# A change to a kernel

A Trainium2 kernel in raw Bass. Each change is traced through the code before it is run; then its result is given, and at the end why.

## The inputs

From the reference program:

~~~python
D_MODEL = 2048
BATCH = 1
SEQ = 256
DEPTH = 1
DEC_BATCH = 8
DEC_SEQ = 8
PAST_LEN = 2048
PAGE_SIZE = 128
N_META = 16
MIX_WIDTH = D_MODEL
GLA_WIDTH = MIX_WIDTH // 2
GLA_HEADS = 4
GLA_DV = GLA_WIDTH // GLA_HEADS
GLA_DK = GLA_DV // 2
GLA_KEY_WIDTH = GLA_HEADS * GLA_DK
GLA_RANK = 16
GLA_GATE_NORM = 16.0
GLA_CHUNK = 64
S5_WIDTH = MIX_WIDTH - GLA_WIDTH
S5_GROUP = 16
S5_GROUPS = S5_WIDTH // S5_GROUP
S5_STATE = 64
N_GROUPS = 4
EXPERTS_PER_GROUP = 8
N_EXPERTS = N_GROUPS * EXPERTS_PER_GROUP
EXPERT_HIDDEN = D_MODEL // 4
TOP_K = 2
EXPERT_BLOCK = 128
EPS = 1e-6
IN_COLS = 2 * GLA_KEY_WIDTH + 2 * GLA_WIDTH + GLA_RANK + S5_WIDTH
kernel_name = 'hymba_gla_s5_hmoe_step'
~~~

The reference program's inputs, by name, type and shape:

~~~text
x_prompt: float32 [1, 256, 2048]
x_sample: float32 [8, 8, 2048]
state_gla: float32 [1, 8, 4, 128, 256]
state_s5_re: float32 [1, 8, 64, 64]
state_s5_im: float32 [1, 8, 64, 64]
meta: float32 [16, 2048]
g_mix: float32 [1, 2048]
w_in: float32 [1, 2048, 4112]
w_gk2: float32 [1, 16, 512]
b_gk: float32 [1, 512]
g_gla: float32 [1, 4, 256]
lam_re: float32 [1, 64, 64]
lam_im: float32 [1, 64, 64]
log_dt: float32 [1, 64]
s5_b_re: float32 [1, 64, 64, 16]
s5_b_im: float32 [1, 64, 64, 16]
s5_c_re: float32 [1, 64, 16, 64]
s5_c_im: float32 [1, 64, 16, 64]
d_skip: float32 [1, 64, 16]
w_glu: float32 [1, 1024, 1024]
b_glu: float32 [1, 1024]
w_out: float32 [1, 2048, 2048]
g_ffn: float32 [1, 2048]
w_rg: float32 [1, 2048, 4]
b_rg: float32 [1, 4]
w_re: float32 [1, 4, 2048, 8]
b_re: float32 [1, 4, 8]
w_gate: float32 [1, 32, 2048, 512]
w_up: float32 [1, 32, 2048, 512]
w_down: float32 [1, 32, 512, 2048]
g_final: float32 [2048]
~~~

## The kernel

This version passes the check below. Parts that the changes do not touch are left out, as marked.

~~~python
import math
from contextlib import ExitStack
import concourse.bass as bass
from concourse import mybir
F32 = mybir.dt.float32
I32 = mybir.dt.int32
U32 = mybir.dt.uint32
BF16 = mybir.dt.bfloat16
ALU = mybir.AluOpType
ACT = mybir.ActivationFunctionType
AX = mybir.AxisListType
D = 2048
KT = D // 128
# ... lines 14 to 32 left out
SPC = CL // DSEQ
NG, EPG, NE, HID = 4, 8, 32, 512
CAP = 32
EPR = 4
SLOTS = EPR * CAP
NA = 2 * TO
NOVF = (NA - 1) // (CAP + 1)
NROUND = NE // EPR
GPAD = 8
NL = GPAD + NE
NOP = (NOVF + EPR - 1) // EPR
EPS = 1e-6
# ... lines 45 to 50 left out
NO_ROW = 4096
# ... lines 52 to 94 left out
def build(nc, A):
    ctx = ExitStack()
    with ctx:
# ... lines 98 to 100 left out
        ps = ctx.enter_context(nc.psum_tensor("ps", [128, 8, 512], F32))
# ... lines 102 to 130 left out
        xr = arena[0:XT_ROWS, at_v:at_v + 3 * D].rearrange("p (t d) -> p t d", t=3)
# ... lines 132 to 146 left out
        Psel = r.take(3, SLOTS)
        slot = r.take(SLOTS)
# ... lines 149 to 151 left out
        fold, slotL = r.take(128), r.take(128)
        Psel2 = Region(arena, r.at, 384).take(3, SLOTS)
        hsel, gfinX = r.take(512), r.take(512)
        xrow0 = Region(arena, at_c + D, D).take(D)
        yq = Region(arena, at_c + D, 512).take(512)
        xcol, wrow, wq, rowf, rowc = r.take(1), r.take(1), r.take(1), r.take(1), r.take(1)
        row_p, row_s = r.take(1).bitcast(I32), r.take(1).bitcast(I32)
        ssq, slotq, slot3 = r.take(4), r.take(1), r.take(1)
        fold2, x4h = r.take(2, CAP), r.take(EPR)
        r = Region(arena, at_b + D, SIZE_B - D)
        xT = r.take(KT, SLOTS)
        GUs = r.take(HID)
        Hs = r.take(4, CAP)
        HT = r.take(4, CAP)
        xrow = r.take(D)
        diag = Region(arena, r.at - D, D).take(3, 4, 128)
# ... lines 168 to 170 left out
        Os = r.take(D)
        slotB, ewtB = r.take(2, TO), r.take(2, TO)
        Wh, Wsel = r.take(2, TO), r.take(TO)
        row_scale, tok = r.take(128), r.take(3, 2)
# ... lines 175 to 196 left out
        S = r.take(H, DV)
# ... lines 198 to 213 left out
        hrow = Region(arena, at_d, 6144).take(3, D)
        hn = Region(arena, at_d + 6144, 6144).take(3, D)
# ... lines 216 to 237 left out
        gfin = Region(arena, at_x2, 2688).take(D)
        xT2 = Region(arena, at_x2, 2688).take(KT, SLOTS)
        next_first = [arena[:, at_x2:at_x2 + 2048], xrow]
        Wsel3 = Region(arena, at_x2 + D, 640).take(TO)
        Os3 = xrow[:, 0:512]
        hlT = Region(arena, at_x2, 2688).take(6, 128)
        r = Region(arena, at_x2 + D, 640)
# ... lines 245 to 252 left out
        ovexp = r.take(EPR * NOP).bitcast(I32)
        novf = r.take(1).bitcast(I32)
        ssum = r.take(16)
# ... lines 256 to 258 left out
        sloti = r.take(SLOTS).bitcast(I32)
        r = Region(arena, at_b + D + 2 * TO, KT * SLOTS - 2 * TO)
# ... lines 261 to 271 left out
        logT = Region(arena, at_b + D, 2 * TO).take(2, TO, parts=NL)
        r = Region(arena, at_b + D + KT * SLOTS, HID + 4 * CAP + 4 * CAP)
        ovcmp = r.take(EPR * NOP, NE)
        ovf = r.take(EPR * NOP)
# ... lines 276 to 360 left out
        weights_used = sem("weights_used")
# ... lines 362 to 368 left out
        gu_copied = sem("gu_copied")
        gu_turned = sem("gu_turned")
        silu_ready = sem("silu_ready")
        hid_ready = sem("hid_ready")
# ... lines 373 to 378 left out
        last_added = sem("last_added")
# ... lines 380 to 382 left out
        fin_ss = [sem(f"fin_ss{t}") for t in range(3)]
        fin_rstd = [sem(f"fin_rstd{t}") for t in range(3)]
# ... lines 385 to 388 left out
        wq_ready = sem("wq_ready")
        rowf_ready = sem("rowf_ready")
# ... lines 391 to 401 left out
        TR = [128, 128, 64]
# ... lines 403 to 414 left out
        hn_rows = nc.dram_tensor("hn_rows", (TO, D), F32, kind="Internal").ap()
        def gate_up(i):
            return ps[:, 1, 256 * (i % 2):256 * (i % 2) + 256].rearrange("p (k x t) -> p k x t", k=4, x=2)
# ... lines 418 to 421 left out
        def _(sp):
# ... lines 423 to 491 left out
            def expert_weights(e, first, pieces, fine=False):
                step = 1 if fine else 2
                for j in pieces[::step]:
# ... lines 495 to 501 left out
                    if first is not None:
                        sp.wait_ge(weights_used, 12 * first + (used - 12))
# ... lines 504 to 558 left out
            with sp.Fori(3, NE - EPR) as e:
                expert_weights(e, e, range(12))
            with sp.If(n_over > 0):
                with sp.Fori(0, NOP) as o:
                    for i in range(EPR):
                        e = sp.value_load(ovexp[0:1, bass.ds(EPR * o + i, 1)], min_val=0, max_val=NE - 1)
                        expert_weights(e, EPR * o + (NE - EPR + i), range(12))
                sp.nop()
            for i in range(EPR):
                order = [0, 2, 1, 3, 4, 6, 5, 7, 8, 9, 10, 11] if i == EPR - 1 else range(12)
                expert_weights(NE - EPR + i, EPR * n_over + (NE - EPR + i), order, i == EPR - 1)
            outs = [A["y_prompt"][0, 0:128, :], A["y_prompt"][0, 128:256, :], A["y_sample"].rearrange("b t d -> (b t) d")]
            for t in range(3):
                sp.wait_ge(fin_ready, t + 1)
                sp.dma_start(outs[t], hn[0:TR[t], t, :]).then_inc(y_stored, 16)
            sp.wait_ge(y_scattered, 32)
        @block.gpsimd
        def _(pool):
# ... lines 577 to 774 left out
            st(gp.memset(ssum, 1.0))
            st(gp.iota(sloti, pattern=[[1, SLOTS]], base=0, channel_multiplier=0))
            st(gp.iota(slotpi, pattern=[[0, 1]], base=0, channel_multiplier=1))
            st(gp.iota(toki, pattern=[[-128, 3]], base=NO_ROW, channel_multiplier=-1))
# ... lines 779 to 787 left out
            st(gp.tensor_copy(tok[:, :, 0], toki))
            st.sync()
            pool.sem_inc(rconst, 1)
            for x in range(2):
                st(gp.tensor_tensor(fold2[:, x], ident[:, 2 * CAP * x:2 * CAP * x + CAP],
                                    ident[:, 2 * CAP * x + CAP:2 * CAP * x + 2 * CAP], ALU.add))
            st(gp.tensor_copy(slotL.rearrange("p (x s) -> p x s", x=4), bc(sloti[:, SLOTS - CAP:SLOTS].unsqueeze(1), 1, 4)))
            st(gp.tensor_scalar(slotq, slotp, float(SLOTS * (NROUND - 1)), None, ALU.add))
            st(gp.tensor_tensor(x4h, hmask, iota32[:, 0:EPR], ALU.mult))
            st.sync()
            st(gp.tensor_scalar(slotL, slotL, float(SLOTS * (NROUND - 1)), None, ALU.add))
            st(gp.tensor_tensor(fold.rearrange("p (x s) -> p x s", x=4), bc(fold2[:, 0:1], 1, 4), bc(fold2[:, 1:2], 1, 4),
# ... lines 800 to 804 left out
            st(gp.tensor_scalar(slot3, xcol, -float(CAP), float(2 * CAP), ALU.mult, ALU.add))
# ... lines 806 to 812 left out
            for x in range(4):
                pool.dma_start(gfinX[CAP * x:CAP * x + CAP], A["g_final"][512 * x:512 * x + 512]
                               .rearrange("(a d) -> a d", a=1).broadcast_to([CAP, 512])).then_inc(gains_loaded, 16)
# ... lines 816 to 841 left out
        def _(act):
# ... lines 843 to 849 left out
            def load_table(func):
                st.sync()
                st(sc.activation(warm, ident[0:1, 0:1], func))
            load_table(ACT.Exp)
# ... lines 854 to 858 left out
            load_table(ACT.Sqrt)
            def square(t):
# ... lines 861 to 863 left out
                ejunk = arena[0:XT_ROWS, D * (t % 2):D * (t % 2) + D]
                sc.activation(ejunk, xr[:, t, :], ACT.Square, accum_out=xss[0:XT_ROWS, t:t + 1]).then_inc(xn_sq, 1)
            def root(t):
                act.wait_ge(xn_rstd, 2 * t + 1)
                sc.activation(xss[0:XT_ROWS, t:t + 1], xss[0:XT_ROWS, t:t + 1], ACT.Sqrt).then_inc(xn_sqrt, 1)
# ... lines 869 to 871 left out
            load_table(ACT.Exp)
# ... lines 873 to 994 left out
            for p in range(len(TILES)):
# ... lines 996 to 1018 left out
                if TILES[p] == ("glu", 5):
                    act.wait_ge(o_sqrt, 1)
                    sc.activation(gss[:, 0:NCH - 1], gss[:, 0:NCH - 1], ACT.Sqrt).then_inc(o_sqrt, 1)
# ... lines 1022 to 1035 left out
            load_table(ACT.Sqrt)
            act.wait_ge(stores, 6 * 16)
            for i in range(8):
                for t in range(3):
# ... lines 1040 to 1042 left out
                    sc.activation(hjunk[0:TR[t]], hrow[0:TR[t], t, 256 * i:256 * i + 256], ACT.Square,
                                  accum_out=ssp[0:TR[t], t, i:i + 1]).then_inc(h_ss, 1)
# ... lines 1045 to 1050 left out
            sc.activation(hss[:, 0:3], hss[:, 0:3], ACT.Sqrt).then_inc(h_rstd, 1)
            def scale_h(t):
                sc.activation(hn[0:TR[t], t, :], hrow[0:TR[t], t, :], ACT.Copy, scale=tok[0:TR[t], t, 1:2])\
                  .then_inc(hn_ready, 1)
            load_table(ACT.Exp)
            for i in range(2):
                act.wait_ge(ex_in, i + 1)
                x_ = (x4.rearrange("p t g -> p (t g)"), x1.rearrange("p t g -> p (t g)"))[i]
                sc.activation(x_, x_, ACT.Exp).then_inc(ex_out, 1)
            def expert(m, i, inputs, last=False, ending=False):
                n = EPR * m + i
                if isinstance(n, int) and n == 0:
                    act.wait_ge(small_done, 1)
                act.wait_ge(gu_turned, n + 1)
                sc.activation(Hs, gate_up(i)[:, :, 0, :], ACT.Silu).then_inc(silu_ready, 1)
                if last:
                    return
                first = isinstance(m, int) and m == 0
                if first and i == 0:
                    return
                act.wait_ge(weights_used, 12 * (n + 1))
                if ending:
                    sc.activation(Os3[0:64], ps[0:64, 6, :], ACT.Copy).then_inc(out_a, 2)
                    return
                if not first:
                    act.wait_ge(sc_done, 6 * m)
                for i_ in (0, 1) if first and i == 1 else (i,):
                    for x in range(2):
                        sc.activation(Os[CAP * i_:CAP * i_ + CAP, 512 * x:512 * x + 512],
                                      ps[CAP * x:CAP * x + CAP, 6 + i_ % 2, :], ACT.Copy).then_inc(out_a, 1)
# ... lines 1081 to 1084 left out
            load_table(ACT.Silu)
            expert(0, 0, 0)
            expert(0, 1, None)
            act.wait_ge(h_rstd, 3)
            for t in range(3):
                scale_h(t)
            expert(0, 2, None)
            expert(0, 3, 1)
            n_over = act.value_load(novf[0:1, 0:1], min_val=0, max_val=NOP)
            with act.Fori(1, NROUND - 1) as m:
                expert(m, 0, None)
                expert(m, 1, None)
                expert(m, 2, None)
                expert(m, 3, m + 1)
            with act.If(n_over > 0):
                with act.Fori(0, NOP) as o:
                    expert(o + (NROUND - 1), 0, o + (NROUND - 1))
                    for i in range(1, EPR):
                        expert(o + (NROUND - 1), i, None)
                act.nop()
            def token_root(t):
                act.wait_ge(last_added, 2 * (t + 1))
                sc.activation(hn[0:TR[t], t, :], hrow[0:TR[t], t, :], ACT.Square, accum_out=ssum[0:TR[t], 8 + t:9 + t])\
                  .then_inc(fin_rstd[t], 1)
                act.wait_ge(fin_ss[t], 1)
                sc.activation(ssum[0:TR[t], 8 + t:9 + t], ssum[0:TR[t], 8 + t:9 + t], ACT.Sqrt).then_inc(fin_rstd[t], 1)
            m_last = n_over + (NROUND - 1)
            expert(m_last, 0, m_last)
            copy_gains((0, 1, 2, 3))
            expert(m_last, 1, None)
            expert(m_last, 2, None, False, True)
            load_table(ACT.Sqrt)
# ... lines 1117 to 1126 stand in the diff
            act.wait_ge(yq_root, 1)
            sc.activation(ssq[:, 1:2], ssq[:, 1:2], ACT.Sqrt).then_inc(yq_root, 1)
        @block.vector
        def _(dve):
            ve = nc.vector
            st = Steps(dve, dve_steps)
            def mean(t):
                v = xss[0:XT_ROWS, t:t + 1]
                dve.wait_ge(xn_sq, t + 1)
                ve.tensor_scalar(v, v, 1.0 / D, EPS, ALU.mult, ALU.add).then_inc(xn_rstd, 1)
            def inverse(t):
                dve.wait_ge(xn_sqrt, t + 1)
                ve.reciprocal(rstd_x[0:XT_ROWS, t, :], bc(xss[0:XT_ROWS, t:t + 1], 1, 128)).then_inc(xn_rstd, 1)
            def part(n):
                t, g = n // 4, n % 4
                dve.wait_ge(xn_turned, n + 1)
                ve.tensor_tensor(xnT[:, 4 * g:4 * g + 4, XT_ROWS * t:XT_ROWS * t + XT_ROWS],
                                 ps[:, XB[n % 4], 0:4 * XT_ROWS].rearrange("p (k t) -> p k t", k=4),
                                 bc(gmix[:, 4 * g:4 * g + 4].unsqueeze(2), 2, XT_ROWS), ALU.mult).then_inc(xn_ready, 1)
            def normalise(g):
                if g < 3:
                    dve.wait_ge(raw_read, g + 1)
                else:
                    dve.wait_ge(proj_done, 1)
                x = xnT[:, 4 * g:4 * g + 4, :]
                ve.tensor_tensor(x, x, bc(rstd_row.unsqueeze(1), 1, 4), ALU.mult).then_inc(xn_ready, 1)
            dve.wait_ge(ldt_loaded, 16)
            ve.tensor_copy(ldt_x, bc(ldt_ld.unsqueeze(2), 2, P)).then_inc(ldt_spread, 1)
            dve.wait_ge(arg_ready, 1)
            ve.reciprocal(pr(RDEN), pr(DEN)).then_inc(dt_ready, 1)
            dve.wait_ge(gmix_loaded, 16)
            for t in range(3):
# ... lines 1159 to 1412 left out
            ve.tensor_scalar(g10, g10, 1.0 / DV, EPS, ALU.mult, ALU.add).then_inc(o_sqrt, 1)
# ... lines 1414 to 1442 left out
            for t in range(3):
                st(ve.tensor_reduce(hss[0:TR[t], t:t + 1], ssp[0:TR[t], t, :], AX.X, ALU.add))
            st.sync()
            ve.tensor_scalar(hss[:, 0:3], hss[:, 0:3], 1.0 / D, EPS, ALU.mult, ALU.add).then_inc(h_rstd, 1)
# ... lines 1447 to 1449 left out
            ve.reciprocal(tok[:, :, 1], hss[:, 0:3]).then_inc(h_rstd, 1)
# ... lines 1451 to 1457 left out
            for t in range(3):
                rr = slice(0, TR[t])
                st(ve.scalar_tensor_tensor(out=Lg[rr, t, :], in0=ps[rr, 4, NL * t:NL * t + NL], scalar=tok[rr, t, 1:2],
# ... lines 1461 to 1495 left out
            st(ve.tensor_scalar(u2[2], u2[0], CAP - 0.5, None, ALU.is_ge))
            st(ve.scalar_tensor_tensor(out=u2[3], in0=eid, scalar=float(CAP), in1=u2[0], op0=ALU.mult, op1=ALU.add))
            st.sync()
            st(ve.scalar_tensor_tensor(out=u2[4], in0=u2[2], scalar=float(NO_ROW), in1=u2[3], op0=ALU.mult, op1=ALU.add))
# ... lines 1500 to 1502 left out
            for t in range(3):
                dve.wait_ge(p_half, t + 1)
                ve.scalar_tensor_tensor(out=Psel[:, t], in0=slot, scalar=u2[4][:, t, 1:2], in1=Psel2[:, t],
# ... lines 1506 to 1508 left out
            st(ve.tensor_scalar(t32[0], cnt, 1.0, 1.0 / CAP, ALU.max, ALU.mult))
            st.sync()
            st(ve.tensor_scalar(t32[1], t32[0], -(CAP + 1) / (2.0 * CAP), MAGIC, ALU.add, ALU.add))
# ... lines 1512 to 1523 left out
            ve.tensor_scalar(rowid, ps[:, 1, 0:1], -1.0, float(NO_ROW), ALU.mult, ALU.add).then_inc(row_known, 1)
# ... lines 1525 to 1536 left out
            st(ve.tensor_scalar(u2[1], u2[1], float(NE - 1), float(CAP), ALU.add, ALU.mult))
# ... lines 1538 to 1544 left out
            st(ve.tensor_tensor(ovcmp[0:1], bc(ovc[0:1, :].unsqueeze(1), 1, EPR * NOP),
                                bc(iota32[0:1, 0:EPR * NOP].unsqueeze(2), 2, NE), ALU.is_le))
# ... lines 1547 to 1556 left out
            def to_diagonals():
                for t in range(3):
                    for k in range(4):
                        src = (destf, ewt)[k // 2][0:TR[t], t, k % 2:k % 2 + 1]
                        ve.tensor_scalar(diag[0:TR[t], t, k, 0:TR[t]], ident[0:TR[t], 0:TR[t]], src, None, ALU.mult)\
# ... lines 1562 to 1566 left out
            def way_back(m, column=slotp):
# ... lines 1568 to 1571 left out
                    dve.wait_ge(sc_done, 6 * m)
                else:
                    dve.wait_ge(whalf, m)
                    ve.tensor_scalar(slotp, slotp, float(SLOTS), None, ALU.add).then_inc(wstep, 1)
                    dve.wait_ge(wstep, m)
                    dve.wait_ge(wsel_ready, m)
                    dve.wait_ge(sc_done, 6 * m)
                ve.scalar_tensor_tensor(out=Wh, in0=slotB, scalar=column, in1=ewtB, op0=ALU.is_equal, op1=ALU.mult)\
                    .then_inc(whalf, 1)
                dve.wait_ge(whalf, m + 1)
                ve.tensor_tensor(Wsel, Wh[:, 0], Wh[:, 1], ALU.add).then_inc(wsel_ready, 1)
            def add_part(m, i, last=False):
                t, j = i // 2, i % 2
                b_ = 4 - 2 * j
                dve.wait_ge(sc_done, 6 * m + i + (7 if last else 1))
                d_ = hrow[0:TR[t], t, 1024 * j:1024 * j + 1024]
                ve.tensor_tensor(d_, d_, ps[0:TR[t], b_:b_ + 2, :].rearrange("p b c -> p (b c)"), ALU.add)\
                    .then_inc(last_added if last else sc_added, 1)
            def expert(m, i, inputs, ahead=None, sel=None, column=slotp, ending=False):
                n, first = EPR * m + i, isinstance(m, int) and m == 0
                back, start, late = i == 0 and not first, first and not i, first and i == 1
                if i == 0 and inputs is not None:
                    x_parts(inputs, xT if first else xT2)
                    if sel is not None and not start:
                        select(sel)
                if back:
                    if ahead is not None:
                        name_row(ahead)
                    add_part(m - 1, 0)
                    add_part(m - 1, 1)
                if ending:
                    for x in range(4):
# ... lines 1604 to 1612 stand in the diff
                    add_part(m - 1, 2)
                    add_part(m - 1, 3)
                if i and inputs is not None:
                    x_parts(inputs)
                dve.wait_ge(silu_ready, n + 1)
                ve.tensor_tensor(HT, Hs, gate_up(i)[:, :, 1, :], ALU.mult)\
                    .then_inc(hid_ready, 1)
# ... lines 1620 to 1625 stand in the diff
                    way_back(m, column)
                elif sel is not None and not start:
                    select(sel)
                if start:
                    return
# ... lines 1631 to 1636 stand in the diff
                for i_ in (0, 1) if late else (i,):
                    for x in range(2, 4):
                        ve.tensor_copy(Os[CAP * i_:CAP * i_ + CAP, 512 * x:512 * x + 512],
                                       ps[CAP * x:CAP * x + CAP, 6 + i_ % 2, :]).then_inc(out_b, 1)
                if late:
                    spread_copies()
                    name_row(ahead)
                    way_back(m, column)
            def name_row(m):
                dve.wait_ge(rows_named, m + 1)
                ve.tensor_scalar(row_scale, ident, ps[:, 3, 1:2], None, ALU.mult)
                ve.tensor_scalar(rowid, ps[:, 3, 0:1], -1.0, float(NO_ROW), ALU.mult, ALU.add).then_inc(row_known, 1)
            def scale_rows(i):
                x = xrow0.rearrange("p (c k) -> p c k", k=KT)[:, :, 4 * i:4 * i + 4]
                ve.tensor_scalar(x, x, ps[:, 1, 1:2], None, ALU.mult).then_inc(rows_scaled, 1)
            def x_parts(m, to=xT):
                first = isinstance(m, int) and m == 0
                if first:
                    dve.wait_ge(rows_loaded, 16)
                    scale_rows(0)
                    scale_rows(1)
                for i in range(4):
                    if first and 1 <= i < 3:
                        scale_rows(i + 1)
                    dve.wait_ge(x_turned, 4 * m + i + 1)
                    ve.tensor_tensor(to[:, 4 * i:4 * i + 4], ps[:, 2 + i % 2, :].rearrange("p (k t) -> p k t", k=4),
                                     bc(gT[:, 4 * i:4 * i + 4].unsqueeze(2), 2, SLOTS), ALU.mult)\
                      .then_inc((xT_a, xT_b)[i % 2], 1)
            def select(m):
                dve.wait_ge(p_ready, 3 * m)
                ve.tensor_scalar(slot, slot, float(SLOTS), None, ALU.add).then_inc(p_step, 1)
                dve.wait_ge(p_step, m)
                for t in range(3):
                    ve.tensor_scalar(Psel[:, t], slot, destf[:, t, 0:1], None, ALU.is_equal).then_inc(p_half, 1)
                dve.wait_ge(p_half, 3 * m + 3)
                for t in range(3):
                    ve.scalar_tensor_tensor(out=Psel[:, t], in0=slot, scalar=destf[:, t, 1:2], in1=Psel[:, t],
                                            op0=ALU.is_equal, op1=ALU.add).then_inc(p_ready, 1)
            expert(0, 0, 0, None, 1)
            expert(0, 1, None, 1)
            expert(0, 2, None)
            expert(0, 3, 1, None, 2)
            dve.wait_ge(hn_ready, 3)
            n_over = dve.value_load(novf[0:1, 0:1], min_val=0, max_val=NOP)
            with dve.Fori(1, NROUND - 1) as m:
                expert(m, 0, None, m + 1)
                expert(m, 1, None)
                expert(m, 2, None)
                expert(m, 3, m + 1, None, m + 2)
            dve.wait_ge(whalf, NROUND - 1)
            st(ve.tensor_scalar(slotp, slotp, float(SLOTS), None, ALU.add))
            st.sync()
            with dve.If(n_over > 0):
                with dve.Fori(0, NOP) as o:
                    expert(o + (NROUND - 1), 0, o + NROUND, None, o + (NROUND + 1))
# ... lines 1692 to 1702 stand in the diff
                ve.scalar_tensor_tensor(out=hn[rr, t, :], in0=hrow[rr, t, :], scalar=ssum[rr, 12 + t:13 + t],
                                        in1=gfin[rr], op0=ALU.mult, op1=ALU.mult).then_inc(fin_ready, 1)
            m_last = n_over + (NROUND - 1)
            dve.wait_ge(rconst, 2)
            expert(m_last, 0, None, None, None, slotq)
            dve.wait_ge(wsel_ready, m_last + 1)
            ve.tensor_reduce(wrow, Wsel, AX.X, ALU.add).then_inc(wrow_ready, 1)
            ve.scalar_tensor_tensor(out=Wh, in0=slotB, scalar=slot3, in1=ewtB, op0=ALU.is_equal, op1=ALU.mult)\
                .then_inc(whalf, 1)
            dve.wait_ge(whalf, m_last + 2)
            ve.tensor_tensor(Wsel3, Wh[:, 0], Wh[:, 1], ALU.add).then_inc(wsel_ready, 1)
            expert(m_last, 1, None)
            dve.wait_ge(p_ready, 3 * (m_last + 2))
            for t in range(3):
                ve.tensor_scalar(Psel[:, t], slotL, destf[:, t, 0:1], None, ALU.is_equal).then_inc(p_half, 1)
            dve.wait_ge(p_half, 3 * (m_last + 3))
            for t in range(3):
                ve.scalar_tensor_tensor(out=Psel[:, t], in0=slotL, scalar=destf[:, t, 1:2], in1=Psel[:, t],
                                        op0=ALU.is_equal, op1=ALU.add).then_inc(p_ready, 1)
            expert(m_last, 2, None, None, None, slotp, True)
            n = EPR * m_last + (EPR - 1)
# ... lines 1724 to 1731 stand in the diff
            dve.wait_ge(rowf_ready, 1)
            ve.tensor_tensor(rowf, rowf, xcol, ALU.add).then_inc(rowf_ready, 1)
            dve.wait_ge(rowf_ready, 2)
            ve.tensor_copy(row_p, rowf).then_inc(rows_ready, 1)
            ve.tensor_scalar(rowc, rowf, 4.0 * SEQ, 4.0 * NO_ROW, ALU.is_lt, ALU.mult).then_inc(rowf_ready, 1)
            dve.wait_ge(rowf_ready, 3)
# ... lines 1738 to 1749 stand in the diff
            ve.scalar_tensor_tensor(out=yq, in0=ps[:, 7, :], scalar=wq, in1=hsel, op0=ALU.mult, op1=ALU.add)\
                .then_inc(yq_ready, 1)
            dve.wait_ge(yq_folded, 1)
            ve.tensor_scalar(ssq[:, 1:2], ps[:, 1, 2:3], 1.0 / D, EPS, ALU.mult, ALU.add).then_inc(yq_root, 1)
            dve.wait_ge(yq_root, 2)
            ve.reciprocal(ssq[:, 2:3], ssq[:, 1:2]).then_inc(yq_root, 1)
            dve.wait_ge(yq_root, 3)
            dve.wait_ge(yq_ss, 1)
            dve.wait_ge(gains_loaded, 7 * 16)
            ve.scalar_tensor_tensor(out=yq, in0=yq, scalar=ssq[:, 2:3], in1=gfinX, op0=ALU.mult, op1=ALU.mult)\
                .then_inc(yq_final, 1)
        @block.tensor
        def _(pe):
            te = nc.tensor
            pe.wait_ge(ident_made, 1)
            pe.wait_ge(lam_loaded, 32)
            for r_ in range(2):
                te.transpose(ps[:, 4, NJ * r_:NJ * r_ + NJ], lam_ld[:, r_, :], ident[0:NJ, 0:NJ])
            pe.wait_ge(ldt_spread, 1)
            te.transpose(ps[:, 4, 2 * NJ:3 * NJ], ldt_x.rearrange("j g p -> j (g p)"), ident[0:NJ, 0:NJ]).then_inc(prm_turned, 1)
            def repeat_turns(count):
                for k in range(count):
                    te.transpose(ps[:, 7, 0:XT_ROWS], xr[:, 1, k % KT:D:KT], ident[0:XT_ROWS, 0:XT_ROWS])
            for n in range(12):
                t, g = n // 4, n % 4
                pe.wait_ge(x_loaded[t], (64, 32, 96)[t])
                if n >= 4:
                    pe.wait_ge(xn_ready, n - 3)
                for k in range(4):
                    mm = te.transpose(ps[:, XB[n % 4], XT_ROWS * k:XT_ROWS * k + XT_ROWS],
                                      xr[:, t, 4 * g + k:D:KT], ident[0:XT_ROWS, 0:XT_ROWS])
                mm.then_inc(xn_turned, 1)
# ... lines 1782 to 1867 left out
            def gla_back(c):
# ... lines 1869 to 1879 left out
                if c:
                    te.matmul(ps[:, 6, 0:DV], PTm[c % 2], Vn[c % 2], start=True, stop=False, skip_group_check=True)
                    for s_ in range(SPC if sample else 1):
                        for h_ in range(H):
# ... lines 1884 to 1886 left out
                            last = s_ == (SPC if sample else 1) - 1
                            mm = te.matmul(ps[rows, 6, 0:DV], lhs, rhs, start=False, stop=last, skip_group_check=True)
# ... lines 1889 to 2034 left out
            for t in range(3):
                mm = te.transpose(ps[0:TR[t], 4, NL * t:NL * t + NL], logT[:, 0, 128 * t:128 * t + TR[t]], ident[0:NL, 0:NL])
# ... lines 2037 to 2039 left out
            for t in range(4):
                for t2 in range(min(t + 1, 3)):
                    mm = te.matmul(ps[:, 4, NE * t:NE * t + NE], (tri16 if t2 == t else ones16)[0:TR[t2]], M01[0:TR[t2], t2, :],
# ... lines 2043 to 2045 left out
            def gather(m):
# ... lines 2047 to 2050 left out
                for i in range(4):
# ... lines 2052 to 2055 left out
                    for k in range(4):
                        for t in range(3):
                            mm = te.matmul(ps[:, 2 + i % 2, SLOTS * k:SLOTS * (k + 1)], hn[0:TR[t], t, 4 * i + k:D:KT],
                                           Psel[0:TR[t], t, :], start=(t == 0), stop=(t == 2))
                    mm.then_inc(x_turned, 1)
            def name_first_rows():
                for t in range(3):
                    pe.wait_ge(p_ready, t + 1)
                    mm = te.matmul(ps[:, 1, 0:2], Psel[0:TR[t], t, :], tok[0:TR[t], t, :], start=(t == 0), stop=(t == 2))
# ... lines 2065 to 2067 left out
            def name_rows(m):
                pe.wait_ge(p_ready, 3 * (m + 1))
                for t in range(3):
                    mm = te.matmul(ps[:, 3, 0:2], Psel[0:TR[t], t, :], tok[0:TR[t], t, :], start=(t == 0), stop=(t == 2))
                mm.then_inc(rows_named, 1)
            def turn_rows(m, quarters=range(4)):
# ... lines 2074 to 2076 left out
                for i in quarters:
# ... lines 2078 to 2083 left out
                    for k in range(4):
                        out = ps[:, 2 + i % 2, SLOTS * k:SLOTS * (k + 1)]
                        if first:
                            mm = te.transpose(out, xrow0[:, 4 * i + k:D:KT], ident)
                        else:
                            mm = te.matmul(out, xrow[:, 4 * i + k:D:KT], row_scale, start=True, stop=True)
                    mm.then_inc(x_turned, 1)
            def spread():
                pe.wait_ge(diag_ready, 12)
                for k in range(4):
# ... lines 2094 to 2096 left out
                    for t in range(3):
                        mm = te.matmul(ps[:, 4 + k, 128 * t:128 * t + TR[t]], ones[0:TR[t], :],
                                       diag[0:TR[t], t, k, 0:TR[t]], start=True, stop=True)
                    if k % 2:
                        mm.then_inc(spread_done, 1)
            def add_back(m, i):
                t, j = i // 2, i % 2
                if i == 0:
                    pe.wait_ge(out_a, 2 * EPR * (m + 1))
                    pe.wait_ge(out_b, 2 * EPR * (m + 1))
# ... lines 2107 to 2109 left out
                for x in range(2):
                    mm = te.matmul(ps[0:TR[t], 4 - 2 * j + x, :], Wsel[:, 128 * t:128 * t + TR[t]],
                                   Os[:, 1024 * j + 512 * x:1024 * j + 512 * x + 512], start=True, stop=True)
                mm.then_inc(sc_done, 1)
            def add_back_pair(m, i):
                t, j = i // 2, i % 2
                if i == 0:
                    pe.wait_ge(gfin_ready, 4)
                    pe.wait_ge(sc_added, 6 * m)
                    pe.wait_ge(out_a, 2 * EPR * m + 4)
                    pe.wait_ge(out_b, 2 * EPR * m + 4)
                    pe.wait_ge(wsel_ready, m + 1)
                elif t == 1:
                    pe.wait_ge(sc_added, 6 * m + i - 1)
                for x in range(2):
                    mm = te.matmul(ps[0:TR[t], 4 - 2 * j + x, :], Wsel[0:2 * CAP, 128 * t:128 * t + TR[t]],
                                   Os[0:2 * CAP, 1024 * j + 512 * x:1024 * j + 512 * x + 512], start=True, stop=True)
                mm.then_inc(sc_done, 1)
            def add_back_third(m, i):
                t, j = i // 2, i % 2
                if i == 0:
                    pe.wait_ge(out_a, 2 * EPR * m + 6)
                    pe.wait_ge(out_b, 2 * EPR * m + 6)
                    pe.wait_ge(wsel_ready, m + 2)
                if i < 2:
                    pe.wait_ge(sc_added, 6 * m + 5 + i)
                else:
                    pe.wait_ge(last_added, i - 1)
                for x in range(2):
                    g = slice(CAP * (2 * j + x), CAP * (2 * j + x) + CAP)
                    mm = te.matmul(ps[0:TR[t], 4 - 2 * j + x, :], Wsel3[g, 128 * t:128 * t + TR[t]], Os3[g, :],
                                   start=True, stop=True)
                mm.then_inc(sc_done, 1)
            def take_rows(m):
                pe.wait_ge(p_ready, 3 * (m + 3))
                for t in range(3):
                    te.matmul(ps[:, 1, 0:1], Psel[0:TR[t], t, :], tok[0:TR[t], t, 0:1], start=(t == 0), stop=(t == 2))
                pe.wait_ge(wrow_ready, 1)
                pe.wait_ge(rconst, 2)
                te.matmul(ps[:, 1, 1:2], fold[SLOTS - CAP:SLOTS, :], wrow[SLOTS - CAP:SLOTS], start=True, stop=True)\
                  .then_inc(rows_named, 1)
                pe.wait_ge(last_added, 6)
                for t in range(3):
                    for x in range(4):
                        mm = te.matmul(ps[CAP * x:CAP * x + CAP, 6, :], Psel[0:TR[t], t, CAP * x:CAP * x + CAP],
                                       hrow[0:TR[t], t, 512 * x:512 * x + 512], start=(t == 0), stop=(t == 2))
                mm.then_inc(hsel_done, 1)
            def spread_gains(quarters):
                pe.wait_ge(gains_loaded, 7 * 16)
                for x in quarters:
                    if x >= 2:
                        pe.wait_ge(gfin_ready, x - 1)
                    te.matmul(ps[:, 2 + x % 2, :], ones[CAP * x:CAP * x + 1, :], gfinX[CAP * x:CAP * x + 1, :],
                              start=True, stop=True).then_inc(gains_spread, 1)
            def expert(m, i, inputs, ahead=None, turned=None, over=False, ending=False):
                n, first = EPR * m + i, isinstance(m, int) and m == 0
                rows, xt = m if turned is None else turned, xT2 if over else xT
                back = i == 0 and not first
                start = first and not i
                late = first and i == 1
                last = ending and i == EPR - 1
                if start:
                    name_first_rows()
                    turn_rows(0, range(2))
                else:
                    if over and i == 0:
                        gather(rows)
                    pe.wait_ge(xT_a, 2 * rows + 2)
                    pe.wait_ge(xT_b, 2 * rows + 2)
                for q in range(4):
                    if start:
                        pe.wait_ge((xT_a, xT_b)[q % 2], q // 2 + 1)
# ... lines 2182 to 2189 stand in the diff
                    elif last or late or (first and i == 2 and q == 1):
                        loads = (3 if q == 1 else 2) if last else n
                        pe.wait_ge(piece_loaded[2 * q - 1], 16 * loads)
                        pe.wait_ge(piece_loaded[2 * q + 1], 16 * loads)
                    for k in range(2):
                        if ending and i == 2 and q == 3 and k == 1:
                            pe.wait_ge(sc_added, 6 * m + 4)
                        for x in range(4):
                            up, at = x // 2, 2 * k + x % 2
                            mm = te.matmul(ps[CAP * x:CAP * x + CAP, 0, :], xt[:, 4 * q + at, CAP * i:CAP * i + CAP],
                                           (next_first[up] if late and q == 0 else wpiece[4 * (q // 2) + 2 * up + q % 2])
                                           [:, HID * at:HID * at + HID],
                                           start=(q == 0 and k == 0), stop=(q == 3 and k == 1))
                        if k == 1:
                            mm.then_inc(weights_used, 2)
                    if start and q < 2:
                        turn_rows(0, range(2 + q, 3 + q))
                    if back and q == 1:
                        if ahead is not None:
                            name_rows(ahead)
                        add_back(m - 1, 0)
                        if ahead is not None:
                            pe.wait_ge(row_known, ahead + 1)
                        add_back(m - 1, 1)
                    if ending and i == 1 and q in (1, 2):
                        pe.wait_ge(sc_added, 6 * m)
                        spread_gains((2 * q - 2, 2 * q - 1))
# ... lines 2217 to 2225 stand in the diff
                elif i and inputs is not None:
                    turn_rows(inputs)
                pe.wait_ge(gu_copied, n + 1)
                if start:
                    pe.wait_ge(rconst, 2)
                for k in range(4):
                    at = 256 * (i % 2) + 2 * CAP * k
# ... lines 2233 to 2238 stand in the diff
                pe.wait_ge(hid_ready, n + 1)
                if first and i == 2:
                    pe.wait_ge(spread_copied, 2)
                if not first or i >= 2:
                    pe.wait_ge(out_a, 2 * (n - 1))
                    pe.wait_ge(out_b, 2 * (n - 1))
                for k in range(4):
                    if k % 2 == 0:
                        pe.wait_ge(piece_loaded[8 + k], 16 * (n + 1))
                    elif last or (late and k == 3):
                        pe.wait_ge(piece_loaded[8 + k], 32 if last and k == 3 else 16)
                    for x in range(4):
                        mm = te.matmul(ps[CAP * x:CAP * x + CAP, 6 + i % 2, :], HT[:, k, :],
# ... lines 2252 to 2257 stand in the diff
            expert(0, 0, 0)
            expert(0, 1, None, 1)
            expert(0, 2, None)
            expert(0, 3, 1)
            pe.wait_ge(small_done, 1)
            n_over = pe.value_load(novf[0:1, 0:1], min_val=0, max_val=NOP)
            with pe.Fori(1, NROUND - 1) as m:
                expert(m, 0, None, m + 1)
                expert(m, 1, None)
                expert(m, 2, None)
                expert(m, 3, m + 1)
            with pe.If(n_over > 0):
                with pe.Fori(0, NOP) as o:
                    for i in range(EPR):
                        expert(o + (NROUND - 1), i, None, None, o + NROUND, True)
                pe.nop()
            for i in range(EPR):
                expert(n_over + (NROUND - 1), i, None, None, NROUND - 1, False, True)
            pe.wait_ge(yq_ss, 1)
            te.matmul(ps[:, 1, 2:3], fold, ssq[:, 0:1], start=True, stop=True).then_inc(yq_folded, 1)
_INS = ["x_prompt", "x_sample", "state_gla", "state_s5_re", "state_s5_im", "meta", "g_mix", "w_in", "w_gk2", "b_gk",
        "g_gla", "lam_re", "lam_im", "log_dt", "s5_b_re", "s5_b_im", "s5_c_re", "s5_c_im", "d_skip", "w_glu", "b_glu",
        "w_out", "g_ffn", "w_rg", "b_rg", "w_re", "b_re", "w_gate", "w_up", "w_down", "g_final"]
_OUTS = {"y_prompt": (1, 256, 2048), "y_sample": (8, 8, 2048), "new_gla_prompt": (1, 1, 4, 128, 256),
         "new_s5_re_prompt": (1, 1, 64, 64), "new_s5_im_prompt": (1, 1, 64, 64), "new_gla_sample": (1, 8, 4, 128, 256),
         "new_s5_re_sample": (1, 8, 64, 64), "new_s5_im_sample": (1, 8, 64, 64)}
def kernel(**inputs):
    import numpy as _np
    import concourse.bacc as _bacc
    from concourse import mybir as _mybir
    from concourse.bass_utils import run_bass_kernel_spmd as _run
    nc = _bacc.Bacc("TRN2", target_bir_lowering=False, num_devices=1)
# ... lines 2290 to 2299 left out
~~~

## The check

Each version is built for the chip and then run in the instruction-level simulator with its race detector on. The run must end, and the outputs must be finite and agree with the reference within bounds. A version can fail by a data race, a semaphore race, a deadlock, NaN or inf, wrong values, a read of memory that it has not written, or a refusal by the build. The simulator fills memory that was never written with NaN and refuses most reads of bytes that still belong to an earlier tile.

## Change 1, to the kernel above

~~~diff
--- before.py
+++ after.py
@@ -1117,10 +1117,10 @@
             for t in range(3):
                 token_root(t)
             load_table(ACT.Silu)
+            expert(m_last, 3, None, True)
+            load_table(ACT.Sqrt)
             act.wait_ge(hsel_done, 1)
             sc.activation(hsel, ps[:, 6, :], ACT.Copy).then_inc(hsel_copied, 1)
-            expert(m_last, 3, None, True)
-            load_table(ACT.Sqrt)
             act.wait_ge(yq_ready, 1)
             act.wait_ge(sc_done, 6 * m_last + 12)
             sc.activation(Os[:, 0:512], yq, ACT.Square, accum_out=ssq[:, 0:1]).then_inc(yq_ss, 1)
@@ -1604,9 +1604,6 @@
                         add_part(m, x)
                 dve.wait_ge(weights_used, 12 * n + 8)
                 ve.tensor_copy(GUs, ps[:, 0, :]).then_inc(gu_copied, 1)
-                if ending:
-                    add_part(m, 4)
-                    add_part(m, 5)
                 if start:
                     select(sel)
                 if back:
@@ -1620,6 +1617,8 @@
                 if back:
                     add_part(m - 1, 4)
                     add_part(m - 1, 5)
+                if ending:
+                    add_part(m, 4)
                 if late:
                     to_diagonals()
                 elif back:
@@ -1631,6 +1630,7 @@
                 dve.wait_ge(weights_used, 12 * (n + 1))
                 if ending:
                     ve.tensor_copy(Os3[64:128], ps[64:128, 6, :]).then_inc(out_b, 2)
+                    add_part(m, 5)
                     return
                 if not first:
                     dve.wait_ge(sc_done, 6 * m)
@@ -1692,11 +1692,13 @@
                     for i in range(1, EPR):
                         expert(o + (NROUND - 1), i, None)
                 dve.nop()
+            def last_mean(t):
+                x_ = ssum[0:TR[t], 8 + t:9 + t]
+                dve.wait_ge(fin_rstd[t], 1)
+                ve.tensor_scalar(x_, x_, 1.0 / D, EPS, ALU.mult, ALU.add).then_inc(fin_ss[t], 1)
             def last_norm(t):
                 rr = slice(0, TR[t])
                 x_ = ssum[rr, 8 + t:9 + t]
-                dve.wait_ge(fin_rstd[t], 1)
-                ve.tensor_scalar(x_, x_, 1.0 / D, EPS, ALU.mult, ALU.add).then_inc(fin_ss[t], 1)
                 dve.wait_ge(fin_rstd[t], 2)
                 ve.reciprocal(ssum[rr, 12 + t:13 + t], x_).then_inc(fin_ss[t], 1)
                 dve.wait_ge(fin_ss[t], 2)
@@ -1724,8 +1726,17 @@
             for x in range(6):
                 add_part(m_last, x, True)
             dve.wait_ge(gfin_ready, 4)
+            last_mean(0)
             last_norm(0)
+            last_mean(1)
+            last_mean(2)
+            dve.wait_ge(weights_used, 12 * n + 8)
+            ve.tensor_copy(GUs, ps[:, 0, :]).then_inc(gu_copied, 1)
             last_norm(1)
+            dve.wait_ge(silu_ready, n + 1)
+            ve.tensor_tensor(HT, Hs, gate_up(EPR - 1)[:, :, 1, :], ALU.mult)\
+                .then_inc(hid_ready, 1)
+            last_norm(2)
             dve.wait_ge(rows_named, NROUND + 1)
             ve.tensor_copy(wq, ps[:, 1, 1:2]).then_inc(wq_ready, 1)
             ve.tensor_scalar(rowf, ps[:, 1, 0:1], -4.0, 4.0 * NO_ROW, ALU.mult, ALU.add).then_inc(rowf_ready, 1)
@@ -1738,12 +1749,6 @@
             ve.tensor_tensor(rowc, rowc, rowf, ALU.add).then_inc(rowf_ready, 1)
             dve.wait_ge(rowf_ready, 4)
             ve.tensor_scalar(row_s, rowc, -4.0 * SEQ, None, ALU.add).then_inc(rows_ready, 1)
-            last_norm(2)
-            dve.wait_ge(weights_used, 12 * n + 8)
-            ve.tensor_copy(GUs, ps[:, 0, :]).then_inc(gu_copied, 1)
-            dve.wait_ge(silu_ready, n + 1)
-            ve.tensor_tensor(HT, Hs, gate_up(EPR - 1)[:, :, 1, :], ALU.mult)\
-                .then_inc(hid_ready, 1)
             dve.wait_ge(hsel_copied, 1)
             dve.wait_ge(wq_ready, 1)
             dve.wait_ge(weights_used, 12 * (n + 1))
@@ -2182,8 +2187,6 @@
                     if last and q < 3:
                         add_back_third(m, 2 * q)
                         add_back_third(m, 2 * q + 1)
-                    if last and q == 2:
-                        take_rows(m)
                     if q % 2 == 0:
                         pe.wait_ge(piece_loaded[2 * q], 16 * (n + 1))
                         pe.wait_ge(piece_loaded[2 * q + 2], 16 * (n + 1))
@@ -2217,9 +2220,6 @@
                     if ending and i == 2 and q == 1:
                         for x in range(4):
                             add_back_pair(m, x)
-                    if ending and i == 2 and q == 3:
-                        add_back_pair(m, 4)
-                        add_back_pair(m, 5)
                 if back:
                     add_back(m - 1, 2)
                     add_back(m - 1, 3)
@@ -2233,6 +2233,10 @@
                     mm = te.matmul(ps[:, 1, at:at + 2 * CAP], GUs[:, k:HID:4], fold2.rearrange("p x t -> p (x t)"),
                                    start=True, stop=True)
                 mm.then_inc(gu_turned, 1)
+                if last:
+                    take_rows(m)
+                if ending and i == 2:
+                    add_back_pair(m, 4)
                 if back:
                     add_back(m - 1, 4)
                     add_back(m - 1, 5)
@@ -2252,6 +2256,8 @@
                                        (next_down[k] if late else wpiece[8 + k])[:, 512 * x:512 * x + 512],
                                        start=(k == 0), stop=(k == 3))
                     mm.then_inc(weights_used, 1)
+                if ending and i == 2:
+                    add_back_pair(m, 5)
                 if late:
                     spread()
                     name_rows(ahead)
~~~

### Trace

1. The hunks, in order.
- Act tail: `expert(m_last, 3, None, True)` and `load_table(ACT.Sqrt)` move ahead of the `hsel_done` wait and the copy of bank 6 into `hsel`.
- DVE `expert`, ending: `add_part(m, 4)`, `add_part(m, 5)` leave their place after the `GUs` copy.
- DVE: `add_part(m, 4)` now follows the `HT` multiply (banks 4-5, `sc_done`, `sc_added`).
- DVE: `add_part(m, 5)` follows the `Os3[64:128]` copy (banks 2-3).
- DVE: `last_mean` is split out of `last_norm` (`ssum`, `fin_rstd`, `fin_ss`).
- DVE tail: the means, the `GUs` copy and the `HT` multiply of the last expert are interleaved with `last_norm`, ahead of the `rows_named` wait.
- DVE tail: the old copies of those lines are removed.
- PE: `take_rows(m)` leaves `q == 2` of the last expert.
- PE: `add_back_pair(m, 4)` and `(m, 5)` leave `q == 3` of expert 2.
- PE: after `gu_turned`, `take_rows(m)` for the last expert (banks 1, 6) and `add_back_pair(m, 4)` for expert 2.
- PE: `add_back_pair(m, 5)` after the down matmuls of expert 2.

2. Numbers. NROUND = 32/4 = 8. With n_over = 0, m_last = 7, expert 2 has n = 30, the last expert n = 31. CAP = 32.

3. Does expert 2 of the ending round close a cycle? PE: pairs 0..3 at q == 1 raise `sc_done` to 6m+4 = 46. DVE adds parts 0..3, copies `GUs`, raising `gu_copied` to 31. PE folds, raises `gu_turned`, then `add_back_pair(7, 4)` (t = 2, no wait) gives `sc_done` 47. It writes banks 4-5; the last DVE read of those, part 2, is covered by `pe.wait_ge(sc_added, 6 * m + 4)` at q == 3, k == 1. DVE does `HT`, then `add_part(7, 4)` on `sc_done >= 47`. PE waits `hid_ready`, runs the down matmuls, then pair 5 gives 48. DVE copies `Os3`, then `add_part(7, 5)` on 48. No cycle there.

4. The counts in `add_back_third`. For i = 0 it waits `sc_added >= 6m+5 = 47`, which is part 4's read of banks 4-5; for i = 1, 48, part 5's read of banks 2-3. Both come, in the same order as before. `sc_done` then runs 49..54, matching `6 * m + i + 7`.

5. Does `Os3 = xrow[:, 0:512]` get written while pair 5 runs? Pair 5 reads `Os` and `Wsel`, separate regions from `xrow`. Bank 6 is read by act on partitions 0:64 and DVE on 64:128 while PE writes banks 2-3. Different banks, so that closes.

6. Does the tail deadlock? DVE after the six last adds: `last_mean(0)`, `last_norm(0)`, `last_mean(1)`, `last_mean(2)`. Act `token_root(t)` squares, waits `fin_ss[t] >= 1`, takes the root. The mean for t = 2 comes before the `GUs` copy, so act finishes all roots without needing PE. DVE copies `GUs` on `weights_used >= 12*31+8 = 380`; PE reaches that after q == 3, needing only `last_added`. PE folds, `gu_turned` = 32. Act then runs Silu, which no longer sits behind `hsel_done`. DVE `HT`, `hid_ready` = 32. `take_rows` needs `p_ready`, `wrow_ready`, `rconst`, `last_added >= 6`, all raised earlier. Every wait is met.

7. The `fin_ss` and `fin_rstd` counts per t keep their order: Square 1, mean 1, Sqrt 2, reciprocal 2. The reciprocal reads `x_` after `fin_rstd >= 2`, which follows the Sqrt. Nothing changes in meaning.

8. Where does the last expert's fold write in bank 1? `at = 256 * (i % 2) + 2 * CAP * k` with i = 3 gives columns 256..511 of bank 1, all 128 partitions. `gate_up(3)` is `ps[:, 1, 256:512]`. Act reads it: `sc.activation(Hs, gate_up(i)[:, :, 0, :], ACT.Silu)`, gated only by `act.wait_ge(gu_turned, n + 1)`.

9. What does PE do right after `mm.then_inc(gu_turned, 1)`? `take_rows(7)` issues `te.matmul(ps[:, 1, 0:1], ...)` three times and `te.matmul(ps[:, 1, 1:2], ...)`, all in bank 1 on all four quadrants. Its waits are `p_ready >= 3 * (m + 3)`, `wrow_ready`, `rconst`; DVE raised these before `expert(m_last, 2, ...)`, so they pass at once. None of them follows the Silu read, and `pe.wait_ge(hid_ready, n + 1)` comes only after `take_rows`. So the PE writes to bank 1 columns 0:2 and the act read of bank 1 columns 256:512 are both released by the same `gu_turned` increment and nothing orders them against each other.

10. Is a different column range safe? The Trainium skill, page "PSUM — Partial Sum Buffer", states that two engines on the same bank and quadrant collide whether they touch the same bytes or disjoint columns, and that PSUM must be guarded by bank and quadrant rather than by address. This pair is a TensorE write against a ScalarE read in bank 1. The DVE read `gate_up(EPR - 1)[:, :, 1, :]` waits only `silu_ready`, so it too is unordered with those writes.

11. How was it before? `take_rows` ran at q == 2, after `add_back_third(m, 0)` waited `out_a` and `out_b` for expert 2, which follow expert 2's Silu and `HT` on their engines. Bank 1 had no reader then, and act's Silu for expert 3 came after `gu_turned`, later than the writes. The move removes that ordering.

12. The later DVE reads `ps[:, 1, 0:2]` after `rows_named >= 9`. The next PE write to bank 1 is `ps[:, 1, 2:3]` behind `yq_ss`, which follows `yq_ready`. That pair stays ordered. The `start=True` matmuls clear bits in bank 1 but keep data, so the gate values themselves survive.

13. Bank 6: `take_rows` writes it after `last_added >= 6`, later than the `Os3` copies covered by `out_a`, `out_b`. Act copies it after `hsel_done` while the down matmuls of expert 3 write bank 6 + 3 % 2 = 7. No conflict there. The `HT` rewrite for n = 31 follows the `weights_used` wait at 380, past expert 2's down reads.

14. Weighing. No cycle and no count error was found. The unordered pair in bank 1, PE writes of `take_rows` against the Silu read and the `HT` read, exists on every schedule as a missing order. The forecast is a data race reported as a PSUM bank conflict; a pass would need the detector to compare by address alone.

Verdict before the run: it fails with a data race (chance of passing: 22 in 100).

### Result

The version failed with a data race.

~~~text
PsumBankConflict: PSUM bank conflict (core 0): Activation READ(ps) and the earlier PE WRITE(ps) both use PSUM bank 1, partitions 0-31, and nothing orders them: the earlier instruction is PE instruction #3729 and engine Activation is only synchronized with PE instructions through #3727.
Prior Instruction I-7371 :  PE Matmult out=[dt.float32@ps_set+512:[[4096, 128], [1, 1]]] in=[dt.float32@arena_set+37186:[[53188, 128], [1, 1]], dt.float32@arena_set+24704:[[53188, 128], [1, 128]]] start_tensor_calc=False stop_tensor_calc=False tile_size=(128, 128) tile_position=(0, 0) 
Current Instruction I-1986 : ACT Activation wait:S[gu_turned]>=R[Activation_tmp_1983] out=[dt.float32@arena_set+29184:[[53188, 128], [1, 128]]] in=[dt.float32@ps_set+768:[[4096, 128], [64, 4], [1, 32]], 0, 1, 0] func=ActivationFunctionType.Silu  update:S[silu_ready]++1
~~~

## Trying a fix

Step 9 found this: I-7371, PE #3729, is a `take_rows` write to bank 1; I-1986 is the Silu read released by `gu_turned`, synchronized only through #3727. A repair must put `take_rows` behind both gate-value readers, which `hid_ready` does.

~~~diff
--- before.py
+++ after.py
@@ -2234,6 +2234,4 @@
                                    start=True, stop=True)
                 mm.then_inc(gu_turned, 1)
-                if last:
-                    take_rows(m)
                 if ending and i == 2:
                     add_back_pair(m, 4)
@@ -2242,4 +2240,6 @@
                     add_back(m - 1, 5)
                 pe.wait_ge(hid_ready, n + 1)
+                if last:
+                    take_rows(m)
                 if first and i == 2:
                     pe.wait_ge(spread_copied, 2)
~~~

With n = 31, `hid_ready` at 32 follows the DVE `HT` read, which follows `silu_ready` and thus the Silu read, so both bank 1 readers finish before `take_rows` writes. DVE issues `HT` before it waits `rows_named`, and act runs Silu before `hsel_done`, so no cycle appears. Counts are unchanged, and the down matmuls write bank 7. The remaining risk is another race, hidden so far, in the moved tail; a pass is likely. Chance of passing: 87 in 100.

The patched version passed the check.

The run confirms that the unordered bank 1 pair is gone and that no further fault showed; the patched version was not run on a chip. The patch cures the fault: the `take_rows` writes now follow both readers. That a repair "must" put them behind both readers was too strong: writes placed ahead of the `gu_turned` increment, as before the change, are ordered against both readers too. It gives up the overlap of `take_rows` with Silu and `HT`. Its bank 6 matmuls wait on `hid_ready` too, although only the four bank 1 matmuls need it. The earlier Silu and the interleaved norms stay.

## Why change 1 failed

The rule stands in the message and in the Trainium skill, "PSUM — Partial Sum Buffer": two engines on one bank and quadrant need an order, even on disjoint columns. Before the change, `take_rows` sat at q == 2, behind `out_a` and `out_b` and ahead of the increment that releases the Silu. By that page a chip is harmed when the accesses overlap: a collision error and wrong read data.

The trace in hindsight. Steps 8 to 10 decided it. Step 10 also named the `HT` read, which the patched version orders as well.

Step 6 is false in "needing only `last_added`": PE also waits on `xT_a`, `xT_b`, `piece_loaded`, `out_a` and `out_b` (62), `wsel_ready` (9) and `sc_added` (47, 48) before `weights_used` reaches 380.

Step 9 is false in "DVE raised these": DVE raises `p_ready` (30) and `wrow_ready`, but the printed increment of `rconst` is `pool.sem_inc(rconst, 1)`, and the one that brings it to 2 is left out. Step 9 also says that `gu_turned` releases both accesses: it releases the Silu, while the `take_rows` writes come next in PE's own program order and wait on no `gu_turned` count.

Step 2 assumed n_over = 0, which nothing printed confirms. The result settles the doubt in step 14: for these two engines' accesses to PSUM the detector compares by bank and quadrant, not by address.

To carry over. When a block of matmuls moves to just after a semaphore increment in raw Bass, list the PSUM banks and quadrants it writes and compare them with those read or written by every engine that this increment releases, directly or through a further increment, as `silu_ready` releases the `HT` read. Where they meet, write another bank or quadrant that no such engine uses, or order the accesses, for example by another wait or the placement of the block. Disjoint columns in one bank and quadrant give no protection.
